# A change to a kernel

A Trainium2 kernel in raw Bass. Each change is traced through the code before it is run; then its result is given, and at the end why.

## The inputs

From the reference program:

~~~python
D_MODEL = 4096
BATCH = 1
SEQ = 256
DEPTH = 1
DEC_BATCH = 1
DEC_SEQ = 32
PAST_LEN = 128
CHUNK = 64
N_META = 16
EPS = 1e-6
V_HEAD = 128
QK_NOPE = 128
QK_ROPE = 64
Q_LORA = 1536
KV_LORA = 512
MLA_HEADS = (D_MODEL // 2) // V_HEAD
MLA_WIDTH = MLA_HEADS * V_HEAD
ATTN_SCALE = (QK_NOPE + QK_ROPE) ** -0.5
ROPE_THETA = 10000.0
Q_BLOCK = 128
ML_DV = 512
ML_DQK = 256
ML_HEADS = (D_MODEL // 2) // ML_DV
ML_WIDTH = ML_HEADS * ML_DV
ML_BLOCK = 16
D_MIX = MLA_WIDTH + ML_WIDTH
OFF_CQ = 0
OFF_CKV = OFF_CQ + Q_LORA
OFF_KPE = OFF_CKV + KV_LORA
OFF_MQ = OFF_KPE + QK_ROPE
OFF_MK = OFF_MQ + ML_HEADS * ML_DQK
OFF_MV = OFF_MK + ML_HEADS * ML_DQK
OFF_MO = OFF_MV + ML_WIDTH
OFF_MI = OFF_MO + ML_WIDTH
OFF_MF = OFF_MI + ML_HEADS
OFF_ZA = OFF_MF + ML_HEADS
OFF_ZB = OFF_ZA + MLA_WIDTH
IN_COLS = OFF_ZB + ML_WIDTH
kernel_name = 'hymba_mla_mlstm_streaming_step'
_drawn_inputs = setup_inputs
def setup_inputs(seed: int = 0) -> dict:
    key = jax.random.key(seed)
    ks = jax.random.split(key, 24)
    nrm = lambda k, shape, s=1.0: s * jax.random.normal(k, shape, jnp.float32)
    gain = lambda k, shape: 1.0 + 0.02 * jax.random.normal(k, shape, jnp.float32)
    return {
        'x_prompt': nrm(ks[0], (BATCH, SEQ, D_MODEL)),
        'x_sample': nrm(ks[1], (DEC_BATCH, DEC_SEQ, D_MODEL)),
        'cache_ckv': nrm(ks[2], (DEC_BATCH, PAST_LEN, KV_LORA)),
        'cache_kpe': nrm(ks[3], (DEC_BATCH, PAST_LEN, QK_ROPE)),
        'state_C': nrm(ks[4], (DEC_BATCH, ML_HEADS, ML_DQK, ML_DV), 0.1),
        'state_n': nrm(ks[5], (DEC_BATCH, ML_HEADS, ML_DQK), 0.5),
        'state_m': nrm(ks[6], (DEC_BATCH, ML_HEADS)),
        'meta_tokens': nrm(ks[7], (N_META, D_MODEL)),
        'norm_gain': gain(ks[8], (D_MODEL,)),
        'w_in': nrm(ks[9], (D_MODEL, IN_COLS), D_MODEL ** -0.5),
        'b_igate': nrm(ks[10], (ML_HEADS,), 0.1),
        'b_fgate': 3.0 + nrm(ks[11], (ML_HEADS,), 0.1),
        'q_a_norm': gain(ks[12], (Q_LORA,)),
        'w_q_up': nrm(ks[13], (Q_LORA, MLA_HEADS * (QK_NOPE + QK_ROPE)), Q_LORA ** -0.5),
        'q_nope_norm': gain(ks[14], (QK_NOPE,)),
        'q_rope_norm': gain(ks[15], (QK_ROPE,)),
        'kv_a_norm': gain(ks[16], (KV_LORA,)),
        'k_rope_norm': gain(ks[17], (QK_ROPE,)),
        'w_kv_up': nrm(ks[18], (KV_LORA, MLA_HEADS * (QK_NOPE + V_HEAD)), KV_LORA ** -0.5),
        'k_nope_norm': gain(ks[19], (QK_NOPE,)),
        'ml_out_norm': gain(ks[20], (ML_HEADS, ML_DV)),
        'w_out': nrm(ks[21], (D_MIX, D_MODEL), D_MIX ** -0.5),
    }
def setup_inputs(seed=0):
    import zlib
    import numpy as np
    out = dict(_drawn_inputs(seed))
    spreads = {}
    factors = {'q_a_norm': 8.0,
     'q_nope_norm': 8.0,
     'q_rope_norm': 8.0,
     'kv_a_norm': 2.787,
     'k_rope_norm': 2.83,
     'k_nope_norm': 8.0,
     'ml_out_norm': 8.0}
    for name, (base, spread) in spreads.items():
        noise = np.random.default_rng([zlib.crc32(name.encode()), seed]).standard_normal(out[name].shape)
        drawn = base * np.exp(spread * noise) if base else spread * noise
        out[name] = __import__('jax').numpy.asarray(drawn.astype(out[name].dtype))
    for name, factor in factors.items():
        out[name] = (out[name] * factor).astype(out[name].dtype)
    return out
~~~

## The kernel

This version passes the check below. Parts that the changes do not touch are left out, as marked.

~~~python
from contextlib import ExitStack
import concourse.bass as bass
import numpy as np
from concourse import mybir
D_MODEL = 4096
SEQ, DEC, PAST, N_META = 256, 32, 128, 16
KV_LORA, Q_LORA, ROPE = 512, 1536, 64
MLA_HEADS, NOPE, V_HEAD = 16, 128, 128
ML_HEADS, DQK, DV = 4, 256, 512
OFF_CQ = 0
OFF_CKV = OFF_CQ + Q_LORA
OFF_KPE = OFF_CKV + KV_LORA
# ... lines 13 to 23 left out
P = 128
NT = N_META + SEQ + DEC
NQ = SEQ + DEC
NKV = NT + PAST
C_SAMPLE = N_META + SEQ
KT = D_MODEL // P
KQ = Q_LORA // P
KC = KV_LORA // P
TOK = [(0, 128), (128, 128), (256, 48)]
# ... lines 33 to 46 stand in the diff
X_BLOCKS = [(0, 256), (256, 512)] + [(a, a + 512) for a in range(512, D_MODEL, 512)]
X_ENDS = {0: (0, 512), 2: (512, 1536), 4: (1536, 2560), 6: (2560, D_MODEL)}
# ... lines 49 to 59 left out
U_ML = U_PAIR + (MLA_HEADS // 2) * PAIR_UNITS
U_GATE = U_ML + ML_HEADS * 2 * KT
U_OUT = U_GATE + 12 * KT
PHASES = [
# ... lines 64 to 71 left out
    ("ml0qk", 1, (1, 1, 1, 1, 2, 4, 3, 3)),
    ("rows", 1, (0, 0, 0, 0, 1, 1, 1, 1)),
    ("ml0v", 1, (1, 1, 1, 1, 0, 0, 0, 0)),
# ... lines 75 to 81 stand in the diff
    ("out2", 1, (1, 1, 1, 1, 1, 1, 1, 0)),
    ("out3", 1, (1, 1, 1, 0, 1, 1, 1, 1)),
# ... lines 84 to 98 left out
def use(phase, bank, nth=0, i=0):
    before, uses = BASE[phase]
    return before[bank] + nth + i * uses[bank]
# ... lines 102 to 109 left out
CONST_COLS = _n
CONST_FIRST = 128 + 112
G_X, G_QA, G_KVA, G_MLO, G_QN, G_KN, G_QR, G_KR, G_N0 = 0, 32, 44, 48, 64, 65, 66, 67, 68
G_ROWS = 76
def shape_constants():
    t = np.zeros((P, CONST_COLS), np.float32)
    def part(name):
        a, w = CONST_AT[name]
        return t[:, a:a + w]
    part("ident")[:] = np.eye(P, dtype=np.float32)
    part("perm")[0:112, :] = np.roll(np.eye(112, dtype=np.float32), N_META, axis=1)
    for b in range(2):
# ... lines 122 to 125 left out
        for f in range(64):
            part("dup")[f, 64 * b + f] = 1.0
    pos = np.concatenate([np.arange(C_SAMPLE), N_META + PAST + np.arange(DEC)]).astype(np.float32)
    inv = np.float32(10000.0) ** (-np.arange(32, dtype=np.float32) / np.float32(32))
    ang = (pos[None, :] * inv.astype(np.float32)[:, None]).astype(np.float32)
# ... lines 131 to 144 stand in the diff
        barred[r, NQ + k0:NQ + k0 + (CHUNK if r < 2 else TAIL)] = NEG
    return t, mask, barred
def gain_columns(inputs):
    t = np.zeros((P, G_ROWS), np.float32)
    for at, name in ((G_X, "norm_gain"), (G_QA, "q_a_norm"), (G_KVA, "kv_a_norm"), (G_MLO, "ml_out_norm"),
                     (G_QN, "q_nope_norm"), (G_KN, "k_nope_norm"), (G_N0, "state_n")):
        rows = np.asarray(inputs[name]).reshape(-1, P)
        t[:, at:at + len(rows)] = rows.T
    for at, name in ((G_QR, "q_rope_norm"), (G_KR, "k_rope_norm")):
        t[0:64, at] = t[64:P, at] = np.asarray(inputs[name])
    return t
def hymba_step(nc, x_prompt, x_sample, cache_ckv, cache_kpe, state_C, state_n, state_m, meta, norm_gain,
# ... lines 157 to 161 left out
    ds = bass.ds
    ctx = ExitStack()
    with ctx:
        def keep(stack):
            return lambda name, shape, dt=f32: stack.enter_context(nc.sbuf_tensor(name, shape, dt))
        def sem(name):
            return ctx.enter_context(nc.semaphore(name))
# ... lines 169 to 172 left out
        con = sb("con", [P, CONST_COLS])
        G = sb("G", [P, G_ROWS])
# ... lines 175 to 185 left out
        ones_r = sb("ones_r", [P, P], f32r)
        ones = ones_r[:, :].bitcast(f32)
        blockones_r = sb("blockones_r", [P, P], f32r)
        def c(name, rows=P):
            a, w = CONST_AT[name]
            return con[0:rows, a:a + w]
        ident, blockones, rot, dup = c("ident"), c("blockones"), c("rot"), c("dup", 72)
# ... lines 193 to 253 left out
        p3 = ExitStack()
        sb3 = keep(p3)
# ... lines 256 to 262 stand in the diff
        Pth = sb3("Pth", [P, 464 + WIDE], f32r)
        Ptl = sb3("Ptl", [P, 464 + WIDE], f32r)
# ... lines 265 to 271 stand in the diff
        wi = sb3("wi", [P, DEC])
        nML = sb3("nML", [P, 2])
        wtmp = sb3("wtmp", [P, 4])
        decay = sb3("decay", [P, 1])
# ... lines 276 to 283 stand in the diff
        hfac = sb3("hfac", [P, 3])
        hn = sb3("hn", [P, 3, DV])
# ... lines 286 to 294 stand in the diff
        p3.close()
        p4 = ExitStack()
        keep(p4)("hT_", [P, 16, NQ])
# ... lines 298 to 307 left out
        bank = [ctx.enter_context(nc.psum_tensor(f"bank{b}", [P, 512], f32)) for b in range(8)]
        full = [sem(f"bank{b}_full") for b in range(8)]
        free = [sem(f"bank{b}_free") for b in range(8)]
# ... lines 311 to 335 left out
        inv_d = sem("prob_inverse")
        pt_zero, prob_zero, ml_zero = sem("probT_zeroed"), sem("prob_zeroed"), sem("mlstm_zeroed")
        mask_in, gb_in = sem("mask_in"), sem("gate_bias_in")
        r_v, r_abs, r_e, r_l, r_c, r_em = (sem(n) for n in ("row_vec", "row_abs", "row_exp", "row_ln", "ccol_done", "emcol_done"))
        m_out = sem("m_out")
        mh_d, e_d, e_x, e_m, p_d = (sem(n) for n in ("Mh_done", "E_diff", "E_exp", "E_masked", "Pt_done"))
        ph_d, pl_d, kwh_d, vth_d = (sem(n) for n in ("Pt_hi", "Pt_lo", "kws_hi", "v_hi"))
        nml_s, nml_d, wt_p, wt_d, wt_x, wt_m, wi_d, dec_d, kws_d = (sem(n) for n in (
            "nML_prompt", "nML_sample", "wtmp_prompt", "wtmp_sample", "wtmp_exp", "wtmp_masked", "wi_done",
            "decay_done", "kws_done"))
        qw_z, qw_d = sem("qw_zero"), sem("qw_done")
# ... lines 347 to 354 stand in the diff
        passed_pe, passed_pool = sem("passed_pe"), sem("passed_pool")
# ... lines 356 to 362 left out
        def _(sp):
# ... lines 364 to 367 left out
            def group(b0, col, src=w_in_t, blocks=KT // 2, width=512, first=0, between=lambda n: None):
                for n in range(first, blocks):
                    s = n % RAW_SLOTS
                    dst = raw[:, s, 0:2 * width].rearrange("p (k c) -> p k c", k=2)
                    load(b0 + n, s, dst, src[:, 2 * n:2 * n + 2, ds(col, width)])
                    between(n)
# ... lines 374 to 442 left out
            def key_rows(m):
                if m == 2:
# ... lines 445 to 448 left out
                    sp.dma_start(kpe_p[0, 256:272, :], kout[0:TAIL, 128:192]).then_inc(kp_out, 16)
                    sp.dma_start(kpe_s[0, :, :], kout[TAIL:48, 128:192]).then_inc(kp_out, 16)
            for n in range(1, MLA_HEADS // 2):
                pair(U_PAIR // 2 + n * (PAIR_UNITS // 2), n, key_rows if n == 1 else lambda m: None)
            def put_state(h, phase, i):
                for d in range(2):
# ... lines 455 to 466 stand in the diff
                    for q in range(2):
                        dst = raw[:, s, 512 * q:512 * q + 512].rearrange("p (s c) -> p s c", s=2)
                        load(b0 + n, s, dst, w_qk_t[:, 2 * n + q, :, ds(h * DQK, DQK)])
                def values(n):
                    if n == 2 and h == 0:
                        for e in range(2):
                            sp.wait_ge(free[5], use("ml0qk", 5, 2 + e) + 1)
                        sp.dma_start(mask[:, :], mlmask).then_inc(mask_in, 16)
# ... lines 475 to 500 left out
            def store_y(g, t):
                phase, b0 = f"out{g + 1}", y_banks(g)[1]
                cs = ds(g * 512, 512)
                dst = (y_p[0, 0:128, cs], y_p[0, 128:256, cs], y_s[0, :, cs])[t]
                sp.wait_ge(free[b0 + t], use(phase, b0 + t) + 1)
# ... lines 506 to 515 stand in the diff
                        fetch_x(g, n - 11)
                return between
            for i in range(0, 8):
                group(U_OUT // 2 + i * (KT // 2), i * 512, w_out_t, between=out_rows(i))
# ... lines 520 to 526 stand in the diff
            sp.wait_ge(ck_out, 32)
# ... lines 528 to 538 left out
        def landed(before, local, extra=0, dmas=1):
            slot = (local // 2) % RAW_SLOTS
# ... lines 541 to 546 stand in the diff
                return [(src, hi, lo)]
            heads = src.rearrange("p (h c) -> p h c", h=2)
            return [(heads[:, :, a:z], hi[:, 2 * a:2 * z].rearrange("p (h c) -> p h c", h=2),
                     lo[:, 2 * a:2 * z].rearrange("p (h c) -> p h c", h=2)) for a, z in ((0, NOPE), (NOPE, NOPE + ROPE))]
        def steps(n, now, after, hooks=lambda k: None):
# ... lines 552 to 563 left out
        def _(act):
# ... lines 565 to 766 left out
            steps(KT, big_units(U_ML, T_ML, 0, 2), big_units(U_ML + KT, T_ML, 2 * turns), attention("ml0qk", 0, 7))
# ... lines 768 to 779 left out
            def row_hooks(k):
# ... lines 781 to 789 left out
                if k == 12:
                    act.wait_ge(r_v, 11)
                    act.wait_ge(full[7], use("rows", 7) + 1)
                    for t, (_, n) in enumerate(MQT):
                        nc.scalar.activation(emcol[0:n, t, :], bank[7][0:n, 4 * t:4 * t + 4], ACT.Exp,
                                             scale=-1.0).then_inc(free[7] if t == 2 else r_em, 1)
            steps(KT, big_units(U_ML + KT, T_ML, 2 * turns), big_units(U_ML + 2 * KT, T_ML, 3 * turns, 2), row_hooks)
            mv_evict("ml0v", 0, 0, 0)
            def mlstm(phase, i, h):
                def hooks(k):
                    if k == 3:
                        act.wait_ge(full[4], use(phase, 4, 0, i) + 1)
                        nc.scalar.copy(Mb[:, :], bank[4][:, 0:NT + 1]).then_inc(free[4], 1)
                        act.wait_ge(free[4], use(phase, 4, 0, i) + 1)
                        act.wait_ge(nml_d, h + 1)
                        nc.scalar.activation(wi[:, :], Mb[:, C_SAMPLE:NT], ACT.Exp, scale=-1.0,
                                             bias=Mb[:, NT:NT + 1]).then_inc(wi_d, 1)
                        nc.scalar.activation(decay[:, :], Mb[:, NT:NT + 1], ACT.Exp,
                                             bias=nML[:, 1:2]).then_inc(dec_d, 1)
                        act.wait_ge(wt_d, h + 1)
# ... lines 810 to 818 stand in the diff
                            nc.scalar.activation(kwh[:, t, :], bank[6][:, 256 * t:256 * t + 256], ACT.Copy,
# ... lines 820 to 835 stand in the diff
                            b = 5 + t
# ... lines 837 to 858 left out
                steps(KT, qk, v, mlstm("ml", h, h))
# ... lines 860 to 908 left out
        def _(dve):
# ... lines 910 to 1144 left out
            steps(KT, big_units(U_ML), big_units(U_ML + KT), attention("ml0qk", 0, 7))
# ... lines 1146 to 1169 left out
            def row_hooks(k):
# ... lines 1171 to 1187 left out
                if k == 6:
                    dve.wait_ge(r_v, 4)
                    tt(R["crow"][:, 0:NT], R["ig"][:, 0:NT], R["bsum"][:, 0:NT], ALU.subtract).then_inc(r_v, 1)
                    dve.wait_ge(r_v, 5)
                    scan(R["Mrow"], R["crow"], 0, C_SAMPLE, 0.0, (ALU.max, ALU.max), R["crow"]).then_inc(r_v, 1)
                    scan(R["Mrow"], R["crow"], C_SAMPLE, NT, gate_b[:, 2:3], (ALU.max, ALU.max), R["crow"])\
                        .then_inc(r_v, 1)
                    nc.vector.tensor_copy(R["Mrow"][:, NT:NT + 1], gate_b[:, 2:3]).then_inc(r_v, 1)
                if k == 7:
                    dve.wait_ge(r_v, 8)
                    tt(R["mrow"][:, 0:NT], R["bsum"][:, 0:NT], R["Mrow"][:, 0:NT], ALU.add).then_inc(r_v, 1)
                    nc.vector.memset(ccol[:, :, :], 0.0).then_inc(r_v, 1)
                    nc.vector.memset(emcol[:, :, :], 1.0).then_inc(r_v, 1)
# ... lines 1201 to 1212 stand in the diff
            def mlstm(phase, i, h):
                first = isinstance(h, int) and h == 0
                def hooks(k):
# ... lines 1216 to 1220 left out
                    if k == 0:
                        dve.wait_ge(free[6], use("rows", 6) + 1)
                        ts_(Mh[0:ML_HEADS, :], R["Mrow"][:, :], ident[0:ML_HEADS, ds(h, 1)], None, ALU.mult).then_inc(mh_d, 1)
                    if k == 3:
                        dve.wait_ge(free[4], use(phase, 4, 0, i) + 1)
                        ts_(nML[:, 0:1], Mb[:, C_SAMPLE - 1:C_SAMPLE], -1.0, None, ALU.mult).then_inc(nml_s, 1)
                        ts_(nML[:, 1:2], Mb[:, NT - 1:NT], -1.0, None, ALU.mult).then_inc(nml_d, 1)
                        dve.wait_ge(nml_s, h + 1)
                        dve.wait_ge(nml_d, h + 1)
                        ts_(wtmp[:, 0:3], ccol[:, :, ds(h, 1)].rearrange("p t a -> p (t a)"), nML[:, 0:1], 0.0,
# ... lines 1231 to 1238 stand in the diff
                        tt(wtmp[:, :], wtmp[:, :], c("rowmask"), ALU.mult).then_inc(wt_m, 1)
                        dve.wait_ge(wt_m, h + 1)
                        dve.wait_ge(wi_d, h + 1)
                        dve.wait_ge(qw_z, 1)
                        for d in range(2):
                            tt(qw[:, d, TAIL:48], mqT[:, d, C_SAMPLE:NT], wi[:, :], ALU.mult).then_inc(qw_d, 1)
                    if k == 6:
                        for t in range(2):
                            dve.wait_ge(kwh_d, 4 * h + t + 1)
                            stt(kwl[:, t, :], bank[6][:, 256 * t:256 * t + 256], wtmp[:, t:t + 1], kwh[:, t, :].bitcast(f32),
# ... lines 1249 to 1269 stand in the diff
                    if k == 16:
                        dve.wait_ge(full[4], use(phase, 4, 2, i) + 1)
# ... lines 1272 to 1275 left out
                        stt(dinv[:, :], dsb[:, :], -1.0, dsb[:, :], ALU.mult, ALU.max).then_inc(dab_d, 1)
# ... lines 1277 to 1289 left out
                    if k == 25:
                        for e in range(4):
                            b = 4 + e
# ... lines 1293 to 1298 stand in the diff
                        for d in range(2):
                            b = 5 + d
# ... lines 1301 to 1311 stand in the diff
                v = big_units(U_ML + 3 * KT + h * (2 * KT))
                steps(KT, qk, v, mlstm("ml", h, h))
                qk_evict("ml", h, h + 1)
                steps(KT, v, big_units(U_ML + 4 * KT + h * (2 * KT)), lambda k: qk_scale("ml", h, h + 1) if k == 1 else None)
                mv_evict("ml", 1, h, h + 1)
                dve.wait_ge(Cs_out, 16 * h + 16)
            def gate_evict(phase, i, g, b0=0):
                for ct in range(4):
                    dve.wait_ge(full[b0 + ct], use(phase, b0 + ct, 0, i) + 1)
# ... lines 1321 to 1337 left out
            def mix(t):
                dve.wait_ge(mix_hi, t + 1)
                src = attnT[:, t, :] if t < 16 else hT[:, t - 16, :]
                tt(mlo[:, t, :], src, mhi[:, t, :].bitcast(f32), ALU.subtract).then_inc(mix_lo, 1)
            def last_gate(k):
# ... lines 1343 to 1351 stand in the diff
                silu(11)(k)
# ... lines 1353 to 1355 left out
            def y_evict(g):
                phase, b0 = y_banks(g)
                for ct in (1, 3):
                    dve.wait_ge(full[b0 + ct], use(phase, b0 + ct) + 1)
                    if g > 0:
                        dve.wait_ge(full[6 - b0], use(phase, 6 - b0) + 1)
                    nc.vector.tensor_copy(yT[:, ct, :], bank[b0 + ct][:, 0:NQ]).then_inc(free[b0 + ct], 1)
            def add_rows(g):
                phase, b0 = f"out{g + 1}", y_banks(g)[1]
# ... lines 1365 to 1381 left out
        def _(pe):
            mm, tr = nc.tensor.matmul, nc.tensor.transpose
            def mm3(out, w_hi, w_lo, m_hi, m_lo, start, stop, opens=False, **kw):
                ins = mm(out, w_hi, m_hi, start=start, stop=False, **kw)
                if opens:
                    ins.then_inc(unit_used, 1)
                mm(out, w_hi, m_lo, start=False, stop=False, **kw)
                return mm(out, w_lo, m_hi, start=False, stop=stop, **kw)
            def apart():
                pe.sem_inc(passed_pe, 1)
            def fill(phase, b, nth=0, i=0):
                before = use(phase, b, nth, i)
                if not (isinstance(before, int) and before == 0):
                    pe.wait_ge(free[b], before)
# ... lines 1396 to 1406 left out
            def group(u, phase, nth, i, c0, hooks=lambda k: None, a_hi=xhi, a_lo=xlo, ready=None, x_ready=False,
                      queries=0, b0=0):
                n = NT - c0
                for k in range(KT):
                    pe.wait_ge(lo_done, u + k + 1)
                    if ready is not None:
                        pe.wait_ge(ready, k + 1)
                    if x_ready:
                        pe.wait_ge(free[4 + k % 4], use("x", 4 + k % 4, k // 4) + 1)
                    for ct in range(4) if k else (0, 2, 1, 3):
                        if k == 0:
                            fill(phase, b0 + ct, nth, i)
                        s = slice(ct * P, ct * P + P)
                        skip = N_META if ct < queries else 0
                        mc = slice(0, NQ) if a_hi is mhi else slice(c0 + skip, NT)
                        ins = mm3(bank[b0 + ct][:, skip:n], whi[:, k % HL_SLOTS, s], wlo[:, k % HL_SLOTS, s],
                                  a_hi[:, k, mc], a_lo[:, k, mc], k == 0, k == KT - 1, k == 0 and ct == 0)
                        if k == KT - 1:
                            ins.then_inc(full[b0 + ct], 1)
                    if k < KT - 1:
                        ins.then_inc(unit_used, 1)
                    hooks(k)
# ... lines 1429 to 1607 left out
            def weighted(phase, i, j, h):
# ... lines 1609 to 1614 left out
                for t, q0, w, at in ((0, 0, 288, 0), (1, 64, 192, 320), (2, 192, 96, 512), (3, 256, 32, 288)):
                    ins = mm(bank[5][:, q0:q0 + w], vt[:, t, vh], probT[:, at:at + w], start=t == 0, stop=t == 3,
                             skip_group_check=True)
# ... lines 1618 to 1647 left out
            def row_hooks(k):
                if k == 1:
                    for b, a in ((4, 64), (5, 68)):
                        fill("rows", b)
                        mm(bank[b][0:WIDE, 0:NT], con[0:72, a:a + WIDE], nraw[:, :], start=True, stop=True)\
# ... lines 1653 to 1661 stand in the diff
                        ins = tr(bank[7][0:n, 4 * t:4 * t + WIDE], rows_["mrow"][0:WIDE, N_META + q0:N_META + q0 + n],
                                 ident[0:WIDE, 0:WIDE])
                    ins.then_inc(full[7], 1)
# ... lines 1665 to 1671 stand in the diff
                        pe.wait_ge(mh_d, h + 1)
                        fill(phase, 4, 0, i)
# ... lines 1674 to 1679 stand in the diff
                                ins = tr(bank[6][:, 256 * t + P * d:256 * t + P * d + P],
                                         mkT[:, d, TOK[t][0]:TOK[t][0] + P], ident)
                        ins.then_inc(full[6], 1)
# ... lines 1683 to 1708 stand in the diff
                        pe.wait_ge(free[7], use(phase, 7, 1, i) + 1)
                        pe.wait_ge(qw_d, 2 * h + 2)
                        pe.wait_ge(C0_in, 16 * (h + 1))
                        for q, (q0, m) in enumerate(MQT):
                            b = 5 + q
                            fill(phase, b, (1, 2, 2)[q], i)
# ... lines 1715 to 1723 stand in the diff
                            ins.then_inc(full[b], 1)
                    if k in (14, 15):
                        if k == 14:
                            fill(phase, 4, 2, i)
                        for q, (q0, m) in enumerate(MQT):
                            if (q == 2) != (k == 15):
                                continue
# ... lines 1731 to 1739 stand in the diff
                                             start=False, stop=d == 1)
# ... lines 1741 to 1751 left out
                    if k == 26:
                        pe.wait_ge(kws_d, 2 * h + 2)
# ... lines 1754 to 1792 stand in the diff
            group(U_GATE, "gate0", 0, 0, N_META, mlstm("gate0", 0, 3))
# ... lines 1794 to 1805 stand in the diff
                for b in range(b0, b0 + 4):
                    pe.wait_ge(free[b], use(phase, b))
                for t, (q0, m) in enumerate(QT):
                    for ct in range(4):
                        ins = tr(bank[b0 + t][0:m, ct * P:ct * P + P], yT[:, ct, q0:q0 + m], ident)
                    ins.then_inc(full[b0 + t], 1)
# ... lines 1812 to 1816 left out
        def _(pool):
            tt, ts_ = nc.gpsimd.tensor_tensor, nc.gpsimd.tensor_scalar
# ... lines 1819 to 1883 left out
            norm_probs("ml0qk", 0, 7, 0)
# ... lines 1885 to 1900 stand in the diff
                for ct in range(4):
                    if src is sg:
# ... lines 1903 to 1925 left out
def kernel(**inputs):
# ... lines 1927 to 1930 left out
    table, mask, barred = shape_constants()
# ... lines 1932 to 1942 left out
~~~

## The check

Each version is built for the chip and then run in the instruction-level simulator with its race detector on. The run must end, and the outputs must be finite and agree with the reference within bounds. A version can fail by a data race, a semaphore race, a deadlock, NaN or inf, wrong values, a read of memory that it has not written, or a refusal by the build. The simulator fills memory that was never written with NaN and refuses most reads of bytes that still belong to an earlier tile.

## Change 1, to the kernel above

~~~diff
--- before.py
+++ after.py
@@ -33,14 +33,16 @@
 TAIL = C_SAMPLE - 256
 X_TOK = [(0, 112), (112, 96), (208, 96)]
 WIDE = 72
-NW = 2
 NKX = NKV + N_META
 PROB = [(0, N_META + P), (256, C_SAMPLE), (560, NKX - 256)]
 PROB_COLS = 864
 QT = [(0, 128), (128, 128), (256, 32)]
 MQT = [(0, 112), (112, 128), (240, 48)]
 MLW = [(0, 288), (288, 176), (464, 48)]
+LAST = NT - 64
+ML_KEYS = [np.arange(0, P), np.arange(P, 2 * P), np.tile(np.arange(LAST, NT), 2)]
 SCRATCH = 1024
+ML_ZERO = 4
 RAW_SLOTS = 4
 HL_SLOTS = 4
 AHEAD = HL_SLOTS - 1
@@ -75,7 +77,6 @@
     ("ml", 3, (2, 2, 2, 2, 4, 5, 6, 5)),
     ("gate0", 1, (1, 1, 1, 1, 4, 5, 6, 5)),
     ("gates", 5, (1, 1, 1, 1, 1, 1, 1, 1)),
-    ("nout", 1, (1, 0, 0, 0, 0, 0, 0, 0)),
     ("gate11", 1, (0, 0, 0, 0, 1, 1, 1, 1)),
     ("out0", 1, (1, 1, 1, 1, 0, 0, 0, 0)),
     ("out1", 1, (1, 1, 1, 0, 1, 1, 1, 1)),
@@ -131,14 +132,13 @@
     part("cos")[:] = np.tile(np.cos(ang), (4, 1))
     part("sin")[:] = np.tile(np.sin(ang), (4, 1))
     part("rowmask")[:, 0:2] = 1.0
-    part("rowmask")[0:TAIL, 2] = 1.0
-    part("rowmask")[TAIL:48, 3] = 1.0
+    part("rowmask")[:, 2] = (ML_KEYS[2] >= 2 * P) & (ML_KEYS[2] < C_SAMPLE)
+    part("rowmask")[:, 3] = ML_KEYS[2] >= C_SAMPLE
     mask = np.zeros((P, 512), np.float32)
-    for (c0, rows), (at, width) in zip(TOK, MLW):
-        s = c0 + np.arange(rows)
+    for (c0, _), s, (at, width) in zip(TOK, ML_KEYS, MLW):
         q = NT - width + np.arange(width)
         same = (s[:, None] < C_SAMPLE) == (q[None, :] < C_SAMPLE)
-        mask[:rows, at:at + width] = (s[:, None] <= q[None, :]) & same
+        mask[:, at:at + width] = (s[:, None] <= q[None, :]) & same & (s[:, None] >= c0)
     barred = np.zeros((3, NQ + NKX), np.float32)
     for r, (q0, q1, k0) in enumerate(((0, CHUNK, N_META + CHUNK), (P, P + CHUNK, N_META + P + CHUNK), (SEQ, NQ, 256))):
         barred[r, q0:q1] = 1.0
@@ -256,7 +256,7 @@
         hT = sb3("hT", [P, 16, NQ])
         mask = sb3("mask", [P, 512])
         kwh = sb3("kwh", [P, 4, DQK], f32r)
-        kwl = sb3("kwl", [P, 4, DQK], f32r)
+        kwl = sb3("kwl", [P, 2, DQK], f32r)
         vth = sb3("vth", [P, 3, DV], f32r)
         vtl = sb3("vtl", [P, 3, DV], f32r)
         E = sb3("E", [P, 464 + WIDE])
@@ -265,7 +265,7 @@
         Mb = sb3("Mb", [P, NT + 1])
         Mh = sb3("Mh", [P, NT + 1])
         rows = {n: sb3(n, [ML_HEADS, NT + 1]) for n in ("bsum", "Mrow")}
-        rows_ = {n: sb3(n, [P, NT + 1]) for n in ("crow", "mrow")}
+        rows_ = {n: sb3(n, [P, NT + w]) for n, w in (("crow", 64), ("mrow", 1))}
         rows.update({n: rows_[n][0:ML_HEADS, :] for n in rows_})
         ccol = sb3("ccol", [P, 3, ML_HEADS])
         emcol = sb3("emcol", [P, 3, ML_HEADS])
@@ -276,8 +276,8 @@
         qw = sb3("qw", [P, 2, WIDE])
         C0 = sb3("C0", [P, 2, DV])
         Cout = sb3("Cout", [P, 4, DV])
-        ncol = sb3("ncol", [P, 16])
-        nrow = sb3("nrow", [16, P])
+        nrow = sb3("nrow", [1, 2 * DQK])
+        n0row = sb3("n0row", [1, DQK])
         dsb = sb3("dsb", [P, 3])
         dinv = sb3("dinv", [P, 3])
         hss = sb3("hss", [P, 3])
@@ -286,9 +286,10 @@
         rows.update({n: hn[0:ML_HEADS, t, 0:NT + 1] for t, n in enumerate(("ig", "xf", "lf"))})
         pm = ExitStack()
         mqT = keep(pm)("mqT", [P, 2, NT])
-        mkT_ = keep(pm)("mkT", [P, NT + 256 + WIDE])
-        mkT = mkT_[:, 0:2 * NT].rearrange("p (d n) -> p d n", d=2)
-        mvT = keep(pm)("mvT", [P, 4, NT])
+        mkD = keep(pm)("mkT", [P, 2, NT + 64])
+        mkT = mkD[:, :, 0:NT]
+        mvD = keep(pm)("mvT", [P, 4, NT + 64])
+        mvT = mvD[:, :, 0:NT]
         pm.close()
         sg = sb3("sg", [P, 4, NQ])
         gt = sb3("gt", [P, 4, NQ])
@@ -347,8 +348,8 @@
         C0_in, Cp_out, Cs_out = sem("C0_in"), sem("C_prompt_out"), sem("C_sample_out")
         den_d, dab_d, dmx_d, din_d = (sem(n) for n in ("den_copied", "den_abs", "den_max", "den_inv"))
         hsq_d, hln_d, hrs_d, hf_d = (sem(n) for n in ("h_squares", "h_ln", "h_rstd", "h_factor"))
-        n_d, n_out = sem("n_prompt_done"), sem("n_out")
-        ml_r = sem("mlstm_row_scaled")
+        n_d, n0_in, n_out = sem("n_prompt_done"), sem("n0_row_in"), sem("n_out")
+        ml_r, dup_d = sem("mlstm_row_scaled"), sem("last_rows_doubled")
         sg_d, gt_d, gm_d = sem("sigmoid_done"), sem("silu_done"), sem("gate_applied")
         mix_hi, mix_lo = sem("mix_hi"), sem("mix_lo")
         xres_in, y_out = sem("xres_in"), sem("y_out")
@@ -455,12 +456,19 @@
                     sp.wait_ge(free[5 + d], use(phase, 5 + d, 4 + d, i) + 1)
                 sp.dma_start(C_s[0, ds(h, 1), :, :].rearrange("a (d p) e -> p (a d) e", p=P),
                              Cout[:, 2:4, :]).then_inc(Cs_out, 16)
+                sp.wait_ge(n_d, h + 1)
+                sp.dma_start(n_p[0, ds(h, 1), :], nrow[:, 0:DQK]).then_inc(n_out, 16)
+                sp.wait_ge(free[7], use(phase, 7, 4, i) + 1)
+                sp.dma_start(n_s[0, ds(h, 1), :], nrow[:, DQK:2 * DQK]).then_inc(n_out, 16)
             def get_state(h):
                 if h:
                     for d in range(2):
                         sp.wait_ge(free[5 + d], use("ml", 5 + d, 4 + d, h - 1) + 1)
                 sp.dma_start(C0[:, :, :], state_C[0, ds(h, 1), :, :].rearrange("a (d p) e -> p (a d) e", p=P))\
                     .then_inc(C0_in, 16)
+                if h:
+                    sp.wait_ge(free[7], use("ml", 7, 4, h - 1) + 1)
+                sp.dma_start(n0row[:, :], state_n[0, ds(h, 1), :]).then_inc(n0_in, 16)
             def ml(b0, h):
                 for n in range(KT // 2):
                     s = n % RAW_SLOTS
@@ -506,10 +514,6 @@
                 sp.dma_start(dst, ytok[0:QT[t][1], t, :]).then_inc(y_out, 16)
             def out_rows(g):
                 def between(n):
-                    if g == 0 and n == 6:
-                        sp.wait_ge(free[0], use("nout", 0) + 1)
-                        sp.dma_start(n_p[0].rearrange("h (r c) -> (h r) c", c=P), nrow[0:8, :]).then_inc(n_out, 16)
-                        sp.dma_start(n_s[0].rearrange("h (r c) -> (h r) c", c=P), nrow[8:16, :]).then_inc(n_out, 16)
                     if g and 8 <= n < 11:
                         store_y(g - 1, n - 8)
                     if 11 <= n < 14:
@@ -520,7 +524,7 @@
             for t in (0, 2):
                 store_y(7, t)
             sp.wait_ge(y_out, 8 * 48)
-            sp.wait_ge(n_out, 32)
+            sp.wait_ge(n_out, 4 * 32)
             sp.wait_ge(Cp_out, 4 * 16)
             sp.wait_ge(Cs_out, 4 * 16)
             sp.wait_ge(m_out, 32)
@@ -541,6 +545,9 @@
             return 16 * extra + 16 * (before[slot] + dmas * (local // (2 * RAW_SLOTS) + 1))
         def raw_unit(local, width):
             return raw[:, (local // 2) % RAW_SLOTS, (local % 2) * width:(local % 2) * width + width]
+        def ml_keys(row, t):
+            at = (0, P, LAST)[t]
+            return row[:, at:at + P]
         def parts(local, width):
             src, hi, lo = raw_unit(local, width), whi[:, local % HL_SLOTS, 0:width], wlo[:, local % HL_SLOTS, 0:width]
             if width != 2 * (NOPE + ROPE):
@@ -810,9 +817,8 @@
                         nc.scalar.activation(wtmp[:, :], wtmp[:, :], ACT.Exp).then_inc(wt_x, 1)
                     if k == 5:
                         act.wait_ge(e_d, 3 * h + 3)
-                        nc.scalar.activation(E[:, 0:464], E[:, 0:464], ACT.Exp, scale=-1.0).then_inc(e_x, 1)
-                        nc.scalar.activation(E[0:48, 464:512], E[0:48, 464:512], ACT.Exp, scale=-1.0).then_inc(e_x, 1)
-                        act.wait_ge(ml_zero, 8)
+                        nc.scalar.activation(E[:, 0:512], E[:, 0:512], ACT.Exp, scale=-1.0).then_inc(e_x, 1)
+                        act.wait_ge(ml_zero, ML_ZERO)
                         act.wait_ge(wt_m, h + 1)
                         act.wait_ge(full[6], use(phase, 6, 0, i) + 1)
                         for t in range(2):
@@ -820,16 +826,15 @@
                                                  scale=wtmp[:, t:t + 1]).then_inc(kwh_d, 1)
                         act.wait_ge(full[7], use(phase, 7, 0, i) + 1)
                         for t in (2, 3):
-                            nc.scalar.activation(kwh[0:48, t, :], bank[7][0:48, 0:256], ACT.Copy,
-                                                 scale=wtmp[0:48, t:t + 1]).then_inc(kwh_d, 1)
+                            nc.scalar.activation(kwh[:, t, :], bank[7][:, 0:256], ACT.Copy,
+                                                 scale=wtmp[:, t:t + 1]).then_inc(kwh_d, 1)
                     if k == 8:
-                        act.wait_ge(p_d, 2 * h + 2)
+                        act.wait_ge(p_d, h + 1)
                         nc.scalar.copy(Pth[:, :], E[:, :]).then_inc(ph_d, 1)
                     if k == 9:
                         for t, b, nth in ((0, 6, 1), (1, 7, 1), (2, 4, 1)):
-                            n = TOK[t][1]
                             act.wait_ge(full[b], use(phase, b, nth, i) + 1)
-                            nc.scalar.copy(vth[0:n, t, :], bank[b][0:n, :]).then_inc(vth_d, 1)
+                            nc.scalar.copy(vth[:, t, :], bank[b][:, :]).then_inc(vth_d, 1)
                     if k == 17:
                         act.wait_ge(din_d, h + 1)
                         for t, (_, n) in enumerate(MQT):
@@ -1201,12 +1206,12 @@
                     nc.vector.memset(dsb[:, :], 1.0).then_inc(r_v, 1)
                     nc.vector.memset(hss[:, :], 1.0).then_inc(r_v, 1)
                     nc.vector.memset(qw[:, :, :], 0.0).then_inc(qw_z, 1)
-                    dve.wait_ge(ml_zero, 8)
+                    dve.wait_ge(ml_zero, ML_ZERO)
                 if k == 13:
                     dve.wait_ge(r_v, 13)
                     dve.wait_ge(full[6], use("rows", 6) + 1)
-                    for t, (_, n) in enumerate(TOK):
-                        nc.vector.tensor_copy(ccol[0:n, t, :], bank[6][0:n, 4 * t:4 * t + 4])\
+                    for t in range(3):
+                        nc.vector.tensor_copy(ccol[:, t, :], bank[6][:, 4 * t:4 * t + 4])\
                             .then_inc(free[6] if t == 2 else r_c, 1)
             steps(KT, big_units(U_ML + KT), big_units(U_ML + 2 * KT), row_hooks)
             mv_evict("ml0v", 0, 0, 0)
@@ -1231,8 +1236,7 @@
                             ALU.add, ALU.min).then_inc(wt_p, 1)
                         ts_(wtmp[:, 3:4], ccol[:, 2, ds(h, 1)], nML[:, 1:2], 0.0, ALU.add, ALU.min).then_inc(wt_d, 1)
                         for t, (at, w) in enumerate(MLW):
-                            n = TOK[t][1]
-                            ts_(E[0:n, at:at + w], Mb[0:n, NT - w:NT], ccol[0:n, t, ds(h, 1)], 0.0,
+                            ts_(E[:, at:at + w], Mb[:, NT - w:NT], ccol[:, t, ds(h, 1)], 0.0,
                                 ALU.subtract, ALU.max).then_inc(e_d, 1)
                     if k == 5:
                         dve.wait_ge(wt_x, h + 1)
@@ -1249,21 +1253,22 @@
                                 ALU.mult, ALU.subtract).then_inc(free[6] if t else kws_d, 1)
                         for t in (2, 3):
                             dve.wait_ge(kwh_d, 4 * h + t + 1)
-                            stt(kwl[0:48, t, :], bank[7][0:48, 0:256], wtmp[0:48, t:t + 1], kwh[0:48, t, :].bitcast(f32),
+                            stt(kwh[64:P, t, :], bank[7][64:P, 0:256], wtmp[64:P, t:t + 1], kwh[64:P, t, :].bitcast(f32),
                                 ALU.mult, ALU.subtract).then_inc(free[7] if t == 3 else kws_d, 1)
                     if k == 7:
                         dve.wait_ge(full[5], use(phase, 5, 0, i) + 1)
-                        dve.wait_ge(e_m, 2 * h + 2)
-                        tt(E[:, 0:464], bank[5][:, 0:464], E[:, 0:464], ALU.mult).then_inc(p_d, 1)
-                        dve.wait_ge(p_d, 2 * h + 1)
-                        tt(E[0:48, 464:512], bank[5][0:48, 464:512], E[0:48, 464:512], ALU.mult).then_inc(p_d, 1)
+                        dve.wait_ge(e_m, h + 1)
+                        tt(E[:, 0:512], bank[5][:, :], E[:, 0:512], ALU.mult).then_inc(p_d, 1)
                     if k == 9:
-                        dve.wait_ge(p_d, 2 * h + 2)
+                        dve.wait_ge(p_d, h + 1)
                         dve.wait_ge(ph_d, h + 1)
                         tt(Ptl[:, :], E[:, :], Pth[:, :].bitcast(f32), ALU.subtract).then_inc(free[5], 1)
+                        dve.wait_ge(free[5], use(phase, 5, 0, i) + 1)
+                        tt(Pth[64:P, 464:512], E[64:P, 464:512], Pth[64:P, 464:512].bitcast(f32), ALU.subtract)\
+                            .then_inc(pl_d, 1)
                     if k == 10:
                         for t, b in ((0, 6), (1, 7), (2, 4)):
-                            n = TOK[t][1]
+                            n = (P, P, 64)[t]
                             dve.wait_ge(vth_d, 3 * h + t + 1)
                             tt(vtl[0:n, t, :], bank[b][0:n, :], vth[0:n, t, :].bitcast(f32), ALU.subtract)\
                                 .then_inc(free[b], 1)
@@ -1293,6 +1298,15 @@
                             dve.wait_ge(full[b], use(phase, b, (3, 2, 3, 3)[e], i) + 1)
                             ts_(hT[:, ds(4 * h + e, 1), :], bank[b][:, 0:NQ], G[:, ds(G_MLO + 4 * h + e, 1)], None,
                                 ALU.mult).then_inc(free[b], 1)
+                    if k == 28:
+                        dve.wait_ge(dec_d, h + 1)
+                        dve.wait_ge(full[7], use(phase, 7, 4, i) + 1)
+                        if h:
+                            dve.wait_ge(n_out, 32 * h)
+                        nc.vector.tensor_copy(nrow[:, 0:DQK], bank[7][0:1, 0:DQK]).then_inc(n_d, 1)
+                        dve.wait_ge(n0_in, 16 * (h + 1))
+                        stt(nrow[:, DQK:2 * DQK], n0row[:, :], decay[0:1, :], bank[7][0:1, DQK:2 * DQK],
+                            ALU.mult, ALU.add).then_inc(free[7], 1)
                     if k == 30:
                         dve.wait_ge(C0_in, 16 * (h + 1))
                         dve.wait_ge(dec_d, h + 1)
@@ -1301,11 +1315,6 @@
                             dve.wait_ge(full[b], use(phase, b, 4 + d, i) + 1)
                             stt(Cout[:, 2 + d, :], C0[:, d, :], decay[:, :], bank[b][:, :], ALU.mult, ALU.add)\
                                 .then_inc(free[b], 1)
-                        dve.wait_ge(full[7], use(phase, 7, 4, i) + 1)
-                        sums = bank[7][:, 0:4 * NW].rearrange("p (d a) -> p d a", a=NW)[:, :, 0:1].rearrange("p d a -> p (d a)")
-                        nc.vector.tensor_copy(ncol[:, ds(2 * h, 2)], sums[:, 0:2]).then_inc(n_d, 1)
-                        stt(ncol[:, ds(8 + 2 * h, 2)], G[:, ds(G_N0 + 2 * h, 2)], decay[:, :], sums[:, 2:4],
-                            ALU.mult, ALU.add).then_inc(free[7], 1)
                 return hooks
             for h in range(0, 3):
                 qk = big_units(U_ML + 2 * KT + h * (2 * KT))
@@ -1343,9 +1352,6 @@
                 silu(10)(k)
                 if 1 <= k <= 16:
                     mix(k - 1)
-                if k == 6:
-                    dve.wait_ge(full[0], use("nout", 0) + 1)
-                    nc.vector.tensor_copy(nrow[:, :], bank[0][0:16, 0:P]).then_inc(free[0], 1)
             steps(KT, big_units(U_GATE + 11 * KT), big_units(U_OUT), last_gate)
             gate_evict("gate11", 0, 11, 4)
             def first_out(k):
@@ -1653,9 +1659,11 @@
                             .then_inc(full[b], 1)
                 if k == 9:
                     pe.wait_ge(r_v, 9)
+                    pe.wait_ge(dup_d, 1)
                     fill("rows", 6)
-                    for t, (c0, n) in enumerate(TOK):
-                        ins = tr(bank[6][0:n, 4 * t:4 * t + WIDE], rows_["crow"][0:WIDE, c0:c0 + n], ident[0:WIDE, 0:WIDE])
+                    for t in range(3):
+                        ins = tr(bank[6][:, 4 * t:4 * t + WIDE], ml_keys(rows_["crow"][0:WIDE, :], t),
+                                 ident[0:WIDE, 0:WIDE])
                     ins.then_inc(full[6], 1)
                     fill("rows", 7)
                     for t, (q0, n) in enumerate(MQT):
@@ -1665,7 +1673,6 @@
             group(U_ML + KT, "ml0v", 0, 0, 0, row_hooks)
             def mlstm(phase, i, h):
                 blocks = [slice(at, at + w) for at, w in MLW]
-                keys = (P, P, WIDE)
                 asks = (112, P, WIDE)
                 def hooks(k):
                     if k == 1:
@@ -1674,6 +1681,7 @@
                         mm(bank[4][:, 0:NT + 1], ones, Mh[:, :], start=True, stop=True)\
                             .then_inc(full[4], 1)
                         qk_ready(h)
+                        pe.wait_ge(dup_d, 2 * h + 2)
                         fill(phase, 6, 0, i)
                         for t in range(2):
                             for d in range(2):
@@ -1683,26 +1691,26 @@
                         fill(phase, 7, 0, i)
                         apart()
                         for d in range(2):
-                            ins = tr(bank[7][0:48, P * d:P * d + P], mkT[:, d, 256:NT], ident)
+                            ins = tr(bank[7][:, P * d:P * d + P], ml_keys(mkD[:, d, :], 2), ident)
                         ins.then_inc(full[7], 1)
                     if k == 3:
                         fill(phase, 5, 0, i)
-                        for t, (c0, _) in enumerate(TOK):
+                        for t in range(3):
                             for d in range(2):
-                                ins = mm(bank[5][0:keys[t], blocks[t]], mkT_[:, d * NT + c0:d * NT + c0 + keys[t]],
+                                ins = mm(bank[5][:, blocks[t]], ml_keys(mkD[:, d, :], t),
                                          mqT[:, d, NT - MLW[t][1]:NT], start=d == 0, stop=d == 1)
                         ins.then_inc(full[5], 1)
                     if k == 8:
-                        pe.wait_ge(ml_r, 4 * h + 4)
+                        pe.wait_ge(dup_d, 2 * h + 3)
                         for t, b, nth in ((0, 6, 1), (1, 7, 1), (2, 4, 1)):
-                            c0, n = TOK[t]
                             fill(phase, b, nth, i)
                             apart()
                             for e in range(4):
-                                ins = tr(bank[b][0:n, P * e:P * e + P], mvT[:, e, c0:c0 + n], ident)
+                                ins = tr(bank[b][:, P * e:P * e + P], ml_keys(mvD[:, e, :], t), ident)
                             ins.then_inc(full[b], 1)
                     if k == 13:
-                        pe.wait_ge(p_d, 2 * h + 2)
+                        pe.wait_ge(p_d, h + 1)
+                        pe.wait_ge(pl_d, h + 1)
                         pe.wait_ge(free[5], use(phase, 5, 0, i) + 1)
                         pe.wait_ge(free[4], use(phase, 4, 1, i) + 1)
                         pe.wait_ge(free[6], use(phase, 6, 1, i) + 1)
@@ -1715,9 +1723,12 @@
                             m = asks[q]
                             for t in range(q + 1):
                                 at = MLW[t][0] + q0 - (NQ - MLW[t][1])
-                                n = keys[t]
-                                ins = mm3(bank[b][0:m, :], Pth[0:n, at:at + m], Ptl[0:n, at:at + m],
-                                          vth[0:n, t, :], vtl[0:n, t, :], t == 0, t == q and q < 2)
+                                out, hi = bank[b][0:m, :], Pth[:, at:at + m]
+                                if t < 2:
+                                    ins = mm3(out, hi, Ptl[:, at:at + m], vth[:, t, :], vtl[:, t, :], t == 0, t == q)
+                                else:
+                                    mm(out, hi, vth[:, 2, :], start=False, stop=False)
+                                    mm(out, hi, vtl[:, 2, :], start=False, stop=False)
                             if q == 2:
                                 for d in range(2):
                                     ins = mm(bank[b][0:m, :], qw[:, d, :], C0[:, d, :], start=False, stop=d == 1)
@@ -1731,9 +1742,8 @@
                             m = P if q == 0 else asks[q]
                             for t in range(q + 1):
                                 at = MLW[t][0] + q0 - (NQ - MLW[t][1])
-                                n = keys[t]
-                                mm(bank[4][0:m, q:q + 1], E[0:n, at:at + m], ones[0:n, 0:1], start=t == 0,
-                                   stop=t == q and q < 2)
+                                once = blockones[:, 0:1] if t == 2 else ones[:, 0:1]
+                                mm(bank[4][0:m, q:q + 1], E[:, at:at + m], once, start=t == 0, stop=t == q and q < 2)
                             if q == 2:
                                 for d in range(2):
                                     ins = mm(bank[4][0:m, q:q + 1], qw[:, d, :], G[:, ds(G_N0 + 2 * h + d, 1)],
@@ -1754,39 +1764,32 @@
                         for d in range(2):
                             b = 5 + d
                             fill(phase, b, 3 + d, i)
-                            for t in range(3):
-                                n = keys[t]
-                                ins = mm3(bank[b][:, :], kwh[0:n, t, P * d:P * d + P], kwl[0:n, t, P * d:P * d + P],
-                                          vth[0:n, t, :], vtl[0:n, t, :], t == 0, t == 2)
-                            ins.then_inc(full[b], 1)
+                            for t in range(2):
+                                mm3(bank[b][:, :], kwh[:, t, P * d:P * d + P], kwl[:, t, P * d:P * d + P],
+                                    vth[:, t, :], vtl[:, t, :], t == 0, False)
+                            mm(bank[b][:, :], kwh[:, 2, P * d:P * d + P], vth[:, 2, :], start=False, stop=False)
+                            mm(bank[b][:, :], kwh[:, 2, P * d:P * d + P], vtl[:, 2, :], start=False, stop=True)\
+                                .then_inc(full[b], 1)
                     if k == 28:
                         for d in range(2):
                             b = 5 + d
                             fill(phase, b, 4 + d, i)
-                            mm3(bank[b][:, :], kwh[0:WIDE, 3, P * d:P * d + P], kwl[0:WIDE, 3, P * d:P * d + P],
-                                vth[0:WIDE, 2, :], vtl[0:WIDE, 2, :], True, True).then_inc(full[b], 1)
-                    if 27 <= k < 30:
-                        t = k - 27
-                        if t == 0:
-                            pe.wait_ge(kws_d, 2 * h + 2)
-                            fill(phase, 7, 4, i)
-                        n = keys[t]
-                        for d in range(2):
-                            for w in (kwh, kwl):
-                                mm(bank[7][:, NW * d:NW * d + NW], w[0:n, t, P * d:P * d + P], ones_r[0:n, 0:NW],
-                                   start=t == 0 and d == 0 and w is kwh, stop=t == 2 and w is kwl, skip_group_check=True)
-                    if k == 30:
-                        for d in range(2):
-                            for w in (kwh, kwl):
-                                ins = mm(bank[7][:, NW * (2 + d):NW * (3 + d)], w[0:WIDE, 3, P * d:P * d + P],
-                                         ones_r[0:WIDE, 0:NW], start=False, stop=w is kwl, skip_group_check=True)
+                            mm(bank[b][:, :], kwh[:, 3, P * d:P * d + P], vth[:, 2, :], start=True, stop=False)
+                            mm(bank[b][:, :], kwh[:, 3, P * d:P * d + P], vtl[:, 2, :], start=False, stop=True)\
+                                .then_inc(full[b], 1)
+                    if k == 27:
+                        pe.wait_ge(kws_d, 2 * h + 2)
+                        fill(phase, 7, 4, i)
+                        for t, w, at in ((0, kwh, 0), (0, kwl, 0), (1, kwh, 0), (1, kwl, 0), (2, kwh, 0), (3, kwh, DQK)):
+                            ins = mm(bank[7][0:WIDE, at:at + DQK], ones_r[:, 0:WIDE], w[:, t, :],
+                                     start=t == 0 and w is kwh, stop=t > 1, skip_group_check=True)
                         ins.then_inc(full[7], 1)
                 return hooks
             def qk_ready(h):
                 for b in range(4):
                     pe.wait_ge(free[b], use("ml0v", b) + 1 + 2 * h)
                 pe.wait_ge(ml_r, 4 * h + 2)
-            pe.wait_ge(ml_zero, 8)
+            pe.wait_ge(ml_zero, ML_ZERO)
             for h in range(0, 3):
                 group(U_ML + 2 * KT + h * (2 * KT), "ml", 0, h, 0, mlstm("ml", h, h), queries=2)
                 group(U_ML + 3 * KT + h * (2 * KT), "ml", 1, h, 0)
@@ -1794,12 +1797,7 @@
             for g in range(0, 5):
                 group(U_GATE + KT + g * (2 * KT), "gates", 0, g, N_META, b0=4)
                 group(U_GATE + 2 * KT + g * (2 * KT), "gates", 0, g, N_META)
-            def normalisers(k):
-                if k == 4:
-                    pe.wait_ge(free[7], use("gates", 7))
-                    fill("nout", 0)
-                    tr(bank[0][0:16, 0:P], ncol[:, :], ident).then_inc(full[0], 1)
-            group(U_GATE + 11 * KT, "gate11", 0, 0, N_META, normalisers, b0=4)
+            group(U_GATE + 11 * KT, "gate11", 0, 0, N_META, b0=4)
             group(U_OUT, "out0", 0, 0, N_META, a_hi=mhi, a_lo=mlo, ready=mix_lo)
             def y_rows(g):
                 phase, b0 = f"out{g + 1}", y_banks(g)[1]
@@ -1885,16 +1883,23 @@
             norm_probs("ml0qk", 0, 7, 1)
             for h in range(2):
                 pool.wait_ge(free[5], use("ml0qk", 5, 2 + h) + 1)
-            for pad in (rows_["mrow"][:, :], Mh[:, :], E[:, 464:464 + WIDE], mkT_[:, 2 * NT:NT + 256 + WIDE]):
+            for pad in (rows_["mrow"][:, :], Mh[:, :], E[:, 512:464 + WIDE]):
                 nc.gpsimd.memset(pad, 0.0).then_inc(ml_zero, 1)
-            for pad in (kwh[:, 2:4, :].rearrange("p a b -> p (a b)"), kwl[:, 2:4, :].rearrange("p a b -> p (a b)"),
-                        vth[:, 2, :], vtl[:, 2, :]):
-                ts_(pad, con[:, 0:512], 0.0, None, ALU.mult).then_inc(ml_zero, 1)
+            ts_(vtl[:, 2, :], con[:, 0:512], 0.0, None, ALU.mult).then_inc(ml_zero, 1)
+            pool.wait_ge(r_v, 5)
+            nc.gpsimd.tensor_copy(rows_["crow"][0:ML_HEADS, NT:NT + 64], rows_["crow"][0:ML_HEADS, LAST:NT])\
+                .then_inc(dup_d, 1)
             pool.wait_ge(mask_in, 16)
             def mlstm(h):
-                pool.wait_ge(e_x, 2 * h + 2)
-                tt(E[:, 0:464], E[:, 0:464], mask[:, 0:464], ALU.mult).then_inc(e_m, 1)
-                tt(E[0:48, 464:512], E[0:48, 464:512], mask[0:48, 464:512], ALU.mult).then_inc(e_m, 1)
+                pool.wait_ge(ml_r, 4 * h + 2)
+                pool.wait_ge(free[3], use("ml", 3, 0, h - 1) + 1 if h else use("ml0qk", 3) + 1)
+                nc.gpsimd.tensor_copy(mkD[:, :, NT:NT + 64], mkT[:, :, LAST:NT]).then_inc(dup_d, 1)
+                pool.wait_ge(ml_r, 4 * h + 4)
+                for b in (1, 3):
+                    pool.wait_ge(free[b], use("ml", b, 1, h - 1) + 1 if h else use("ml0v", b) + 1)
+                nc.gpsimd.tensor_copy(mvD[:, :, NT:NT + 64], mvT[:, :, LAST:NT]).then_inc(dup_d, 1)
+                pool.wait_ge(e_x, h + 1)
+                tt(E[:, 0:512], E[:, 0:512], mask[:, :], ALU.mult).then_inc(e_m, 1)
             for h in range(0, ML_HEADS):
                 mlstm(h)
             def apply(g, dst, at, src):
~~~

### Trace

1. The hunks, in order.
   - Constants: `NW` goes; `LAST = 304 - 64 = 240`, `ML_KEYS` and `ML_ZERO = 4` come. Phase `nout` goes.
   - `rowmask` columns 2 and 3, and the mask, are rebuilt over 128 rows.
   - Tensors: `kwl` has 2 slots, `crow` is NT+64 wide, `nrow` is [1,512], `n0row` is new, `ncol` goes; `mkD` and `mvD` have 64 spare columns.
   - Semaphores: `n0_in` and `dup_d` are new, `pl_d` is put to use.
   - SP: n outputs move to `put_state`, an n load comes in `get_state`; the final `n_out` count is 128.
   - ScalarE and VectorE: `E`, `kwh`, `vth`, `ccol` use all rows; lo parts go into rows 64 to 127; an n step appears at k 28.
   - TensorE: 128-key operands, shorter product lists, n sums as rows of bank 7.
   - Pool: fewer memsets, three kinds of duplicating copy, one mask multiply.

2. Algebra of the folded third key tile. Rows r and r+64 both hold key 240+r. `rowmask` column 2 keeps keys 256..271 and column 3 keeps 272..303, in both halves. The mask adds `s >= c0`, so keys 240..255 give zero. ScalarE writes hi into all rows of `kwh[:, t, :]`; VectorE then writes `kwh[64:P, t, :]` as product minus hi. `vth[:, 2, :]` has v_hi in both halves; `vtl[0:64, 2, :]` has v_lo, and rows 64..127 are zeroed by `ts_(vtl[:, 2, :], con[:, 0:512], 0.0, ...)`. Thus kwh·vth gives hi·hi + lo·hi, and kwh·vtl gives hi·lo. These are the three terms of `mm3`.

3. The same for P. At k 9 VectorE writes `Pth[64:P, 464:512]`. For q = 2 and t = 2, `at = 464 + 240 - (288 - 48) = 464`, so 464:536 is read. Columns 512..535 are copies of the zeroed `E[:, 512:536]`. The denominator reads fp32 `E` with `blockones[:, 0:1]`, whose 64-row block the name and the two-block loop indicate, so each key counts once. For q = 0, `at = 0` and m = 128 stays inside E; q = 1 gives 112 and 288, as formerly.

4. Could the in-place lo write race? ScalarE's copy increments `ph_d`, which VectorE awaits; VectorE then awaits its own `free[5]` from the `Ptl` op before rewriting Pth; TensorE awaits `pl_d >= h + 1`. For kwh, `kwh_d >= 4h+t+1` precedes the rewrite; t = 2 increments `kws_d`, t = 3 increments `free[7]`. TensorE at k 27 waits `kws_d >= 2h+2` and `fill(phase, 7, 4, i)`, covering both. In0 is PSUM and in1 SBUF, one PSUM input, legal.

5. Padding counts. Memsets: mrow, Mh, E pad, three; the vtl multiply makes four, equal to `ML_ZERO`. The removed zeroes of mkT, kwh and vth have no readers left uncovered: `ml_keys` reads 128 columns, at 0, 128 and 240..367, all written; kwh and vth get 128 full rows. Bank 5 is written on all partitions in 0..511 before `tt(E[:, 0:512], ...)`.

6. `dup_d`: crow gives 1, head h gives 2h+2 (keys) and 2h+3 (values), all by Pool. TensorE waits 1, 2h+2 and 2h+3. The crow copy waits `r_v >= 5`, the increment of the crow subtraction. Pool raises ml_zero to 4 before that wait, and VectorE's ml_zero wait is at k 7, after r_v 5, so there is no cycle.

7. Is the source of the key copy complete? Pool waits `ml_r >= 4h+2` and `free[3]`. For h = 1, `use("ml", 3, 0, 0) + 1` is the eviction of head 1's keys, the group with i = 0. For values, `free[1]`, `free[3]` and `ml_r >= 4h+4` are awaited. The eviction helpers are left out; the counts fit two banks by ml_r and two by free. Rewriting of mkT for head h+1 follows TensorE's hooks, which waited on dup_d, through `full`. Pool's overwrite of the spare columns follows the previous head's reads the same way. No gap shows.

8. Crow rows 4..71. `ml_keys(rows_["crow"][0:WIDE, :], 2)` reads columns 304..367, and Pool fills only rows 0..3 there. Do rows 4..71 have a writer? The old read also took rows 4..71 of columns 256..303, and no printed line wrote those, so their initialiser lies in left-out lines. If it covers the tensor, the new columns are covered; its extent is not printed. Their transposed columns are never copied into ccol, which takes four columns per t. This stays a residual risk.

9. n sums. Six matmuls go into `bank[7][0:72, ...]`: start only on t = 0 kwh at column 0; columns 256..511 are written at t = 3 without start. The Trainium skill states that a first matmul clears written-bits for the whole 2 KiB bank on the quadrants written, so the second half overwrites. Slots 0 and 1 sum hi and lo; slots 2 and 3 hold both in rows. VectorE reads partition 0, and `decay[0:1, :]` and n0row are on partition 0.

10. n traffic. At head h VectorE waits `n_out >= 32h` before writing nrow; by then exactly 2h DMAs exist, so no partial count passes. SP waits `n_d >= h+1`, then `free[7]`. n0row is reloaded after `free[7]` of h-1, and read after `n0_in >= 16(h+1)`. Could the k 28 wait hang? VectorE already waits `Cs_out, 16*h+16` at the end of heads 0 to 2, and the n DMAs follow that DMA in `put_state`, needing only increments from k 28. TensorE's k 27 hook does not need VectorE's k 28.

11. Removal of `nout`: `use` is computed from the table, and the TensorE write, VectorE eviction and SP reads all go together. The dropped `free[7]` wait is repeated by `fill` in gate11.

12. Space and overlays. Growth in bytes: pm end +1440, crow +252, nrow +1536, n0row +1024, ncol -64, kwl -2048, about 2.1 KiB. The total cannot be formed. Tensors overlaid on these bytes in other phases are left out, so whether one meets nrow or n0row without a wait is not decided by print.

13. Weighing. The algebra, counts and orders close. The riskiest new access is the TensorE read of Pool's doubled columns, closed by `pe.wait_ge(dup_d, 2 * h + 2)` and `pe.wait_ge(dup_d, 2 * h + 3)`. The remaining doubt is the unseen crow initialiser and the overlays. The forecast is that it passes.

Verdict before the run: it passes the check (chance of passing: 69 in 100).

### Result

The version passed the check.

## Why change 1 passed

A near version read memory that it had not written, or went out of bounds:

~~~text
RuntimeError: Attempt to read data for sbuf tensor Ptl (id: 61) accessed memory that's potentially conflicting with
  - qn (line 166, 
~~~

From that version to this one:

~~~diff
--- before.py
+++ after.py
@@ -1263,7 +1263,8 @@
                         dve.wait_ge(p_d, h + 1)
                         dve.wait_ge(ph_d, h + 1)
+                        tt(Ptl[:, :], E[:, :], Pth[:, :].bitcast(f32), ALU.subtract).then_inc(free[5], 1)
+                        dve.wait_ge(free[5], use(phase, 5, 0, i) + 1)
                         tt(Pth[64:P, 464:512], E[64:P, 464:512], Pth[64:P, 464:512].bitcast(f32), ALU.subtract)\
                             .then_inc(pl_d, 1)
-                        tt(Ptl[:, 0:464], E[:, 0:464], Pth[:, 0:464].bitcast(f32), ALU.subtract).then_inc(free[5], 1)
                     if k == 10:
                         for t, b in ((0, 6), (1, 7), (2, 4)):
~~~

The narrow place is the low part of P. For q = 2, t = 1 the code gives `at = MLW[t][0] + q0 - (NQ - MLW[t][1])` = 288 + 240 - (288 - 176) = 416 with m = 72, so TensorE reads `Ptl[:, at:at + m]`, columns 416 to 487. That runs 24 columns past 464, where the third block starts.

`tt(Ptl[:, :], E[:, :], ...)` writes all 536 columns, so that read meets written bytes. The line stands first and `dve.wait_ge(free[5], use(phase, 5, 0, i) + 1)` follows, because the full subtraction also reads `Pth[64:P, 464:512]`, which the next op overwrites.

The near version wrote only `Ptl[:, 0:464]`. Its message says a read of `Ptl` met bytes that potentially conflict with `qn`, an earlier tensor. The message is cut off and does not name the reader; it is likely this matmul, as the only printed `Ptl` read with t < 2 that goes past 464. The deciding rule is the check's: most reads of bytes still belonging to an earlier tile are refused. The kernel before the change had the same full-width line. The 24 extra columns only feed output rows 48 to 71, beyond the 48 queries of the third block.

On a chip. No chip run of this version is shown, and a pass in the simulator leaves that open.

The trace in hindsight. Step 4 came nearest: it orders the `Ptl` subtraction, the `free[5]` wait and the `Pth` rewrite. No step tests the width of the `Ptl` write. Step 3 works q = 2 only for t = 2 and leaves out q = 2, t = 1, whose columns 416 to 487 need columns past 464.

Step 13 put the riskiest access on the doubled columns; the near run points to `Ptl` instead. Step 7 rests on left-out eviction helpers, step 8 on a left-out initialiser, and step 12 on left-out overlays. The pass settles that space sufficed.

To carry over. When a block's product terms are dropped and its low-part buffer could shrink, compute start plus padded width of every remaining read of that buffer: a neighbouring block's padded read can cross into the columns no longer written.
